# A change to a kernel

A Trainium2 kernel in Tile for eight cores. Each change is traced through the code before it is run; then its result is given, and at the end why.

## The inputs

From the reference program:

~~~python
D_MODEL = 1024
BATCH = 1
SEQ = 1024
DEPTH = 2
GROUP_WIDTH = D_MODEL // 2
D_MIX = 3 * GROUP_WIDTH
BLOCK = 128
RMS_EPS = 1e-6
NEG_INF = -1e30
MLA_HEADS = 8
MLA_NOPE_DIM = 64
MLA_ROPE_DIM = 32
MLA_QK_DIM = MLA_NOPE_DIM + MLA_ROPE_DIM
MLA_V_DIM = 64
MLA_Q_LORA = 256
MLA_KV_LORA = 128
ROPE_THETA = 10000.0
CONV_DIM = GROUP_WIDTH
CONV_WIDTH = 3
SWA_HEADS = 8
SWA_KV_HEADS = 2
SWA_GROUP = SWA_HEADS // SWA_KV_HEADS
SWA_HEAD_DIM = 64
SWA_WINDOW = 128
IN_SPLITS = (
    MLA_Q_LORA, MLA_KV_LORA, MLA_ROPE_DIM, GROUP_WIDTH,
    CONV_DIM, CONV_DIM, CONV_DIM, GROUP_WIDTH,
    SWA_HEADS * SWA_HEAD_DIM, SWA_KV_HEADS * SWA_HEAD_DIM,
    SWA_KV_HEADS * SWA_HEAD_DIM, GROUP_WIDTH,
)
IN_COLS = sum(IN_SPLITS)
kernel_name = "hymba_mla_shortconv_swa_hybrid"
_drawn_inputs = setup_float32
def setup_float32(seed: int = 0) -> dict:
    key = jax.random.key(0)
    ks = jax.random.split(key, 14)
    f32 = jnp.float32
    def nrm(k, shape, scale):
        return jax.random.normal(k, shape, f32) * scale
    def gain(k, n):
        return 1.0 + 0.02 * jax.random.normal(k, (DEPTH, n), f32)
    return {
        "x": jax.random.normal(ks[0], (BATCH, SEQ, D_MODEL), f32),
        "norm_g": gain(ks[1], D_MODEL),
        "w_in": nrm(ks[2], (DEPTH, D_MODEL, IN_COLS), D_MODEL ** -0.5),
        "mla_q_a_norm": gain(ks[3], MLA_Q_LORA),
        "mla_w_qb": nrm(ks[4], (DEPTH, MLA_Q_LORA, MLA_HEADS * MLA_QK_DIM), MLA_Q_LORA ** -0.5),
        "mla_kv_a_norm": gain(ks[5], MLA_KV_LORA),
        "mla_w_kvb": nrm(ks[6], (DEPTH, MLA_KV_LORA, MLA_HEADS * (MLA_NOPE_DIM + MLA_V_DIM)), MLA_KV_LORA ** -0.5),
        "mla_q_norm": gain(ks[7], MLA_QK_DIM),
        "mla_k_norm": gain(ks[8], MLA_QK_DIM),
        "conv_w": nrm(ks[9], (DEPTH, CONV_WIDTH, CONV_DIM), CONV_WIDTH ** -0.5),
        "swa_q_norm": gain(ks[10], SWA_HEAD_DIM),
        "swa_k_norm": gain(ks[11], SWA_HEAD_DIM),
        "swa_sinks": nrm(ks[12], (DEPTH, SWA_HEADS), 0.5),
        "w_out": nrm(ks[13], (DEPTH, D_MIX, D_MODEL), D_MIX ** -0.5),
    }
def setup_float32(seed=0):
    import zlib
    import numpy as np
    out = dict(_drawn_inputs(seed))
    spreads = {}
    factors = {'norm_g': 2.693,
     'mla_q_a_norm': 8.0,
     'mla_kv_a_norm': 8.0,
     'mla_q_norm': 8.0,
     'mla_k_norm': 8.0,
     'swa_q_norm': 8.0,
     'swa_k_norm': 8.0,
     'swa_sinks': 200.0}
    for name, (base, spread) in spreads.items():
        noise = np.random.default_rng([zlib.crc32(name.encode()), seed]).standard_normal(out[name].shape)
        drawn = base * np.exp(spread * noise) if base else spread * noise
        out[name] = __import__('jax').numpy.asarray(drawn.astype(out[name].dtype))
    for name, factor in factors.items():
        out[name] = (out[name] * factor).astype(out[name].dtype)
    return out
def setup_inputs():
    return {k: jnp.asarray(v).astype(jnp.bfloat16) for k, v in setup_float32(0).items()}
~~~

## The kernel

This version passes the check below. Parts that the changes do not touch are left out, as marked.

~~~python
import numpy as np
import ml_dtypes
import concourse.bass as bass
import concourse.tile as tile
from concourse import mybir
from concourse.libnrt import PhysicalAddress, get_dma_mask_from_physical, logical_to_physical_core_id
from concourse.kernels.custom_comms.operand import DstId, remote_transfer
A = mybir.AluOpType
F = mybir.ActivationFunctionType
BF = mybir.dt.bfloat16
H = mybir.dt.float16
F32 = mybir.dt.float32
X = mybir.AxisListType.X
# ... lines 14 to 20 left out
def _tables():
# ... lines 22 to 26 left out
    blk = np.zeros((128, 128), np.float32)
# ... lines 28 to 34 left out
    bias = np.zeros((4, 128, 4, 256), np.float32)
# ... lines 36 to 45 left out
    flag = np.repeat((np.arange(8) >= 2).astype(np.float32), 128)[:, None]
    t["rope"] = np.concatenate([co, co, -si, si, flag], axis=1).astype(np.float32)
    return t
class K:
    pass
def kernel(tc, ins, outs):
# ... lines 52 to 61 left out
    with ExitStack() as es:
        cp = es.enter_context(tc.sbuf_pool(name="const", bufs=1))
        wp = es.enter_context(tc.sbuf_pool(name="w", bufs=1))
        ap_ = es.enter_context(tc.sbuf_pool(name="act", bufs=1))
        sp = es.enter_context(tc.sbuf_pool(name="small", bufs=2))
        pp = es.enter_context(tc.psum_pool(name="ps", bufs=1))
        nc.scalar.preload_act_table_set("natural_log_exp_and_others")
        def psF(shape, dt=F32):
            return pp.tile(shape, dt, name="psF", tag="F", bufs=8)
        x_bf = ap_.tile([128, 1024], BF, name="x_bf")
# ... lines 72 to 77 stand in the diff
        ident16 = cp.tile([128, 128], H, name="ident16")
        nc.vector.tensor_copy(out=ident16[:], in_=ident)
        epst = cp.tile([128, 1], F32, name="epst")
        nc.vector.memset(epst[:], EPS)
        onec = cp.tile([128, 1], BF, name="onec")
        nc.vector.memset(onec[:], 1.0)
        rope = cp.tile([128, 65], F32, name="rope")
        flag = rope[:, 64:65]
        bias = [cp.tile([128, 4, 256], BF, name=f"bias{b}") for b in range(2)]
        W = [K(), K()]
        prev_dma = []
        def wload(out, in_, eng=None):
            d = (eng or nc.sync).dma_start(out=out, in_=in_)
            if len(prev_dma) >= 4:
                tc.add_manual_dep(d.ins, prev_dma[-4].ins.name,
# ... lines 93 to 96 left out
        def load_weights(l, part):
# ... lines 98 to 107 left out
            elif part == 1:
                w.sq = wp.tile([128, 8, 256], BF, name=f"wsq{l}", tag="wsq")
                w.skv = wp.tile([128, 8, 2, 64], BF, name=f"wskv{l}", tag="wskv")
                w.sg = wp.tile([128, 8, 256], BF, name=f"wsg{l}", tag="wsg")
                w.c = wp.tile([128, 8, 4, 256], BF, name=f"wc{l}", tag="wc")
                w.gm = wp.tile([128, 8, 512], BF, name=f"wgm{l}", tag="wgm", bufs=1)
# ... lines 114 to 132 left out
                    ld_gm()
            else:
                w.o = wp.tile([128, 8, 1024], BF, name=f"wo{l}", tag="wo", bufs=2)
                wo = w_out[l].rearrange("(c p) n -> p c n", p=128)
                wod = w_out[l].rearrange("(c q p) n -> p c q n", p=128, q=2)
                for i in range(2):
                    for q in range(2):
# ... lines 140 to 157 stand in the diff
            e.dma_start(out=S_.gc[:, :, 1], in_=ins["mla_k_norm"][:, 0:64].rearrange("l p -> p l"))
            for h in range(2):
                e.dma_start(out=S_.gs[64 * h:64 * h + 64, :, 0], in_=ins["swa_q_norm"].rearrange("l p -> p l"))
                e.dma_start(out=S_.gs[64 * h:64 * h + 64, :, 1], in_=ins["swa_k_norm"].rearrange("l p -> p l"))
            e.dma_start(out=S_.sink[:], in_=ins["swa_sinks"][:, bass.ds(par * 4, 4)].unsqueeze(0)
                        .to_broadcast([128, 2, 4]))
            for l in range(2):
# ... lines 165 to 170 stand in the diff
            cc, ss_ = rope[:, 0:32], rope[:, 32:64]
            gqf = cp.tile([128, 2, 32], F32, name="gqf")
            g.tensor_scalar(out=gqf[:], in0=S_.gq[:], scalar1=sc, scalar2=None, op0=A.mult)
            T4 = cp.tile([128, 2, 4, 32], F32, name="T4")
            for l in range(2):
                for i, src in ((0, gqf), (2, S_.gk)):
# ... lines 177 to 185 stand in the diff
            g.tensor_scalar(out=gcf[:], in0=S_.gc[:, :, 0], scalar1=sc, scalar2=None, op0=A.mult)
            g.tensor_tensor(out=gcol[0:64, :], in0=gcf[:], in1=S_.gc[:, :, 1], op=A.mult)
            gsw = cp.tile([128, 2], F32, name="gsw_")
            g.tensor_scalar(out=gsw[:], in0=S_.gs[:, :, 0], scalar1=0.125, scalar2=None, op0=A.mult)
            gsw2 = cp.tile([128, 2], F32, name="gsw2")
            g.tensor_tensor(out=gsw2[:], in0=gsw[:], in1=S_.gs[:, :, 1], op=A.mult)
            nsink = cp.tile([128, 2, 4], F32, name="nsink")
            for l in range(2):
                g.tensor_scalar(out=nsink[:, l, :].rearrange("p (h m) -> p h m", h=2),
                                in0=S_.sink[:, l, :].rearrange("p (m h) -> p h m", h=2), scalar1=-1.0, scalar2=None,
                                op0=A.mult)
            cwf = cp.tile([128, 2, 2, 3], F32, name="cwf")
            g.tensor_copy(out=cwf[:], in_=S_.cw[:])
# ... lines 199 to 205 stand in the diff
                w.cwf = cwf[:, l]
        def prep_diag(l):
            w = W[l]
            w.dg = cp.tile([128, 2, 3, 128], H, name=f"dg{l}", tag="dg")
            for m in range(2):
                for j in range(3):
                    nc.vector.tensor_scalar(out=w.dg[:, m, j, :], in0=ident16[:], scalar1=w.cwf[:, m, j:j + 1],
                                            scalar2=None, op0=A.mult)
# ... lines 214 to 227 left out
        def rsqrt(out_, in_, scale, bias_ap):
            t = sp.tile(list(in_.shape), F32, name="rs_t", tag=f"rs{in_.shape[-1]}")
            nc.scalar.activation(out=t[:], in_=in_, func=F.Ln, bias=bias_ap, scale=scale)
            nc.scalar.activation(out=out_, in_=t[:], func=F.Exp, scale=-0.5)
        def arms():
            for arm in tc.SwitchCoreId([POOL], n=512):
                me = arm.logical % 8
# ... lines 235 to 239 left out
        def low8(mask):
            bits = [b for b in range(16) if mask >> b & 1]
            assert len(bits) >= 8
            return sum(1 << b for b in bits[:8])
        def pair_send(name, dst, dst_slot, src_of):
            with tc.collective(replica_groups=GROUPS, shared_outs=[dst[:]], sems=1, stream="pair",
                               alternate_barrier_sems=True) as cc:
                for me, target, arm in arms():
                    tr = []
                    for d in range(2):
                        pa, mask = target((me & ~1) | d)
                        mask &= 0x00FF if d == (me & 1) else 0xFF00
                        assert mask.bit_count() == 8
                        tr.append(remote_transfer(dst_ids=[DstId(rid=pa.rid, pnc=pa.pnc)], dma_engine_mask=mask,
# ... lines 254 to 268 stand in the diff
                n = cc.remote_dma_broadcast_einops(dst[:], src[:], remote_sem=cc.sems[0], **pat)
                cc.wait_inc(cc.sems[0], n, acquire=[dst[:]])
        def gate(ps, shape, name):
            xc = ap_.tile(shape, H, name="gxc", tag="gxc", bufs=2)
            nc.vector.tensor_scalar(out=xc[:], in0=ps, scalar1=-40.0, scalar2=None, op0=A.max)
            t = ap_.tile(shape, F32, name="gt", tag="gt", bufs=1)
            nc.scalar.activation(out=t[:], in_=xc[:], func=F.Exp, scale=-1.0)
            nc.scalar.activation(out=t[:], in_=t[:], func=F.Ln, bias=1.0)
            s = ap_.tile(shape, H, name="gs16", tag="gs16", bufs=1)
            nc.scalar.activation(out=s[:], in_=t[:], func=F.Exp, scale=-1.0)
# ... lines 279 to 281 left out
        qkv_s = ap_.tile([128, 8, 258], H, name="qkv_s")
        nc.vector.memset(qkv_s[:, :, 256:258], 1.0)
        kTm = ap_.tile([128, 1024], H, name="kTm")
        nc.vector.memset(kTm[96:97, :], 1.0)
        tpar = nc.tensor.partition_id() % 2
        E_ = mybir.EngineType
        es.enter_context(tc.manual_schedule(engines={E_.PE, E_.Activation, E_.DVE, E_.Pool}))
        def gate_a(ps, shape):
            xc = ap_.tile(shape, H, name="gxc", tag="gxc", bufs=2)
            nc.vector.tensor_scalar(out=xc[:], in0=ps, scalar1=-40.0, scalar2=None, op0=A.max)
            return xc
        def gate_b(xc, shape):
            t = ap_.tile(shape, F32, name="gt", tag="gt", bufs=1)
            nc.scalar.activation(out=t[:], in_=xc[:], func=F.Exp, scale=-1.0)
            nc.scalar.activation(out=t[:], in_=t[:], func=F.Ln, bias=1.0)
            s = ap_.tile(shape, H, name="gs16", tag="gs16", bufs=1)
            nc.scalar.activation(out=s[:], in_=t[:], func=F.Exp, scale=-1.0)
            return s
        def gate_c(xc, s, shape, name):
            g = ap_.tile(shape, H, name=name, tag=name)
            nc.vector.tensor_tensor(out=g[:], in0=xc[:], in1=s[:], op=A.mult)
            return g
        warm = cp.tile([128, 512], H, name="warm")
        nc.vector.memset(warm[:], 0.0)
        def heat(n):
            pw = psF([128, 512])
# ... lines 308 to 313 stand in the diff
            ss = sp.tile([128, 2], F32, name="ss")
            xg_ = ap_.tile([128, 1024], H, name="xg_", tag="xg_")
            for n in range(2):
                sl = slice(n * 512, (n + 1) * 512)
                junk = ap_.tile([128, 512], BF, name="junk", tag="junk")
                nc.scalar.activation(out=junk[:], in_=x_cur[n], func=F.Square, accum_out=ss[:, n:n + 1])
                nc.vector.tensor_tensor(out=xg_[:, sl], in0=x_cur[n], in1=gx[:, l, sl], op=A.mult)
            sst = sp.tile([128, 1], F32, name="sst")
            nc.vector.tensor_tensor(out=sst[:], in0=ss[:, 0:1], in1=ss[:, 1:2], op=A.add)
            r = sp.tile([128, 1], F32, name="r")
# ... lines 324 to 327 left out
            for n in range(2):
                pt = psF([128, 4, 128])
                for k in range(4):
                    nc.tensor.matmul(pt[:, k, :], lhsT=xg_[:, (4 * n + k) * 128:(4 * n + k + 1) * 128], rhs=dr[:],
                                     start=True, stop=True)
                if n == 0:
                    nc.vector.tensor_copy(out=hown[:, 0:4], in_=pt[:])
                else:
                    nc.scalar.copy(out=hown[:, 4:8], in_=pt[:])
            h2 = ap_.tile([128, 2, 8, 128], H, name="h2", tag="h2")
# ... lines 338 to 343 stand in the diff
                for k in range(8):
                    nc.tensor.matmul(pl[:, m, :], lhsT=w.lat[:, k, m * 128:(m + 1) * 128], rhs=hown[:, k, :],
                                     start=(k == 0), stop=(k == 7))
            for m in (2, 0, 1):
                pl_mm(m)
            for k in range(8):
                nc.tensor.matmul(pm[:, 0:32], lhsT=hown[:, k, :], rhs=w.lat[:, k, 384:416],
                                 start=(k == 0), stop=(k == 7))
            lsq = ap_.tile([128, 3, 128], BF, name="lsq", tag="lsq")
            nc.scalar.activation(out=lsq[:], in_=pl[:], func=F.Square)
# ... lines 354 to 357 left out
            pg = None
            if l == 1:
                pg = psF([128, 512])
# ... lines 361 to 368 left out
            pkvs = [psF([128, 4, 128]) for n in range(2)]
# ... lines 370 to 384 left out
            nc.vector.tensor_scalar(out=eq[:], in0=mkr[:, 32:33], scalar1=EPS / 256, scalar2=EPS * EPS, op0=A.mult,
                                    op1=A.add)
            rkv = sp.tile([128, 1], F32, name="rkv")
            rsqrt(rkv[:], mkr[:, 33:34], 1.0 / 128, epst[:])
            kr2 = sp.tile([128, 32], F32, name="kr2")
            skr = sp.tile([128, 1], F32, name="skr")
            nc.scalar.activation(out=kr2[:], in_=mkr[:, 0:32], func=F.Square, accum_out=skr[:])
            sqk = ap_.tile([128, 8, 64], F32, name="sqk", tag="sqk")
            for n in range(2):
                nc.scalar.activation(out=sqk[:, 4 * n:4 * n + 4], in_=pkvs[n][:, :, 0:64], func=F.Square, scale=rkv[:])
# ... lines 395 to 400 stand in the diff
            nc.vector.tensor_tensor(out=ku[:, 0:16], in0=mkr[:, 16:32], in1=w.k2[:, 0:16], op=A.mult)
            nc.vector.tensor_tensor(out=ku[:, 16:32], in0=mkr[:, 0:16], in1=w.k2[:, 16:32], op=A.mult)
            nc.vector.tensor_tensor(out=kt[:], in0=kt[:], in1=ku[:], op=A.add)
            ek = sp.tile([128, 1], F32, name="ek")
            nc.vector.tensor_scalar(out=ek[:], in0=skr[:], scalar1=1.0 / 96, scalar2=EPS, op0=A.mult, op1=A.add)
            q1 = ap_.tile([128, 8, 32], F32, name="q1", tag="q1")
            q2 = ap_.tile([128, 8, 32], F32, name="q2", tag="q2")
            st = sp.tile([128, 16], F32, name="st")
            def qrope(n):
                hs = slice(4 * n, 4 * n + 4)
                nc.vector.tensor_tensor(out=q1[:, hs], in0=pqs[n][:, :, 64:96],
                                        in1=w.t1.unsqueeze(1).to_broadcast([128, 4, 32]), op=A.mult)
                nc.vector.tensor_tensor(out=q2[:, hs, 0:16], in0=pqs[n][:, :, 80:96],
                                        in1=w.t2[:, 0:16].unsqueeze(1).to_broadcast([128, 4, 16]), op=A.mult)
                nc.vector.tensor_tensor(out=q2[:, hs, 16:32], in0=pqs[n][:, :, 64:80],
                                        in1=w.t2[:, 16:32].unsqueeze(1).to_broadcast([128, 4, 16]), op=A.mult)
            qrope(0)
            nc.vector.tensor_reduce(out=st[:, 8:16], in_=sqk[:], axis=X, op=A.add)
            rk = sp.tile([128, 8], F32, name="rk")
            rsqrt(rk[:], st[:, 8:16], 1.0 / 96, ek[:])
            qrope(1)
# ... lines 422 to 430 stand in the diff
                hs = slice(4 * n, 4 * n + 4)
                nc.vector.tensor_tensor(out=qkv_s[:, hs, 96:160], in0=pkvs[n][:, :, 0:64],
                                        in1=rkk[:, hs].unsqueeze(2).to_broadcast([128, 4, 64]), op=A.mult)
            nc.vector.tensor_tensor(out=qkv_s[:, :, 160:192], in0=kt[:].unsqueeze(1).to_broadcast([128, 8, 32]),
                                    in1=rk[:].unsqueeze(2).to_broadcast([128, 8, 32]), op=A.mult)
            nc.vector.tensor_tensor(out=q1[:], in0=q1[:], in1=q2[:], op=A.add)
            for n in range(2):
                hs = slice(4 * n, 4 * n + 4)
                nc.vector.tensor_tensor(out=qkv_s[:, hs, 0:64], in0=pqs[n][:, :, 0:64],
                                        in1=rq[:, hs].unsqueeze(2).to_broadcast([128, 4, 64]), op=A.mult)
            nc.vector.tensor_tensor(out=qkv_s[:, :, 64:96], in0=q1[:],
# ... lines 442 to 447 stand in the diff
                                 rhs=h2[:, :, k, :], start=(k == 0), stop=(k == 7))
            ssk = ap_.tile([64, 256], BF, name="ssk", tag="ssk")
            nc.scalar.activation(out=ssk[:], in_=pk[0:64, 0:256], func=F.Square)
            pv = psF([128, 2, 64])
            for b in range(2):
                for k in range(8):
                    nc.tensor.matmul(pv[:, b, :], lhsT=h2[:, b, k, :], rhs=w.skv[:, k, 1, :], start=(k == 0),
                                     stop=(k == 7))
            nc.tensor.matmul(pk[0:64, 256:512], lhsT=blk[0:64, 0:64], rhs=ssk[:], start=True, stop=True)
            ha = ap_.tile([128, 196], H, name="ha", tag="ha")
            vS = ap_.tile([128, 3, 64], H, name="vS", tag="vS")
            nc.scalar.copy(out=vS[:, 1:3, :], in_=pv[:])
# ... lines 460 to 486 stand in the diff
            nc.vector.tensor_copy(out=ha[:, 192:196].rearrange("p (a b) -> p a b", a=2), in_=U[:, :, 256:258])
# ... lines 488 to 515 stand in the diff
                two = t >= 2
                nm = sp.tile([128, 2], H, name="nm", bufs=4)
                nm2 = sp.tile([128, 2, 2], F32, name="nm2") if two else None
                nms_[t] = nm
                for i in range(2):
                    qb = 2 * t + i
                    d0 = qb * 128
                    for kh in range(1 + two):
                        a = kh * 512
                        n = min(d0 + 128, a + 512) - a
                        ps = psF([128, 512])
# ... lines 527 to 534 left out
                        dst = nm2[:, kh, i:i + 1] if two else nm[:, i:i + 1]
# ... lines 536 to 545 left out
            def sexp(t):
                for jp in range(t + 1):
                    ps = psF([128, 512])
# ... lines 549 to 568 left out
            def pv_mm(t):
                po = psF([128, 2, 66])
                for i in range(2):
                    qb = 2 * t + i
                    for j in range(qb + 1):
                        c0 = 256 if j == 2 * t + 1 else (j % 2) * 256 + i * 128
                        nc.tensor.matmul(po[:, i, :], lhsT=pTs[t, j // 2][:, c0:c0 + 128], rhs=qkv[:, j, 192:258],
                                         start=(j == 0), stop=(j == qb))
                rl = sp.tile([128, 2, 1], F32, name="rl")
                nc.vector.reciprocal(out=rl[:], in_=po[:, :, 64:65])
                nc.vector.tensor_tensor(out=o_s[:, 2 * t:2 * t + 2, :], in0=po[:, :, 0:64],
# ... lines 580 to 586 stand in the diff
            sexp(3)
            smax(1)
            proj_mm(psg, w.sg, (1,))
# ... lines 590 to 729 stand in the diff
                nc.vector.tensor_tensor(out=xr[:, sl], in0=x_cur[n], in1=prt[:, sl], op=A.add)
# ... lines 731 to 739 stand in the diff
                        for me, target, arm in arms():
                            pa, mask = target(0)
                            cc.remote_dma_fused([remote_transfer(
                                dst_ids=[DstId(rid=pa.rid, pnc=pa.pnc)], dma_engine_mask=mask,
                                remote_sem=cc.sems[0].sem, src=x_new[:, sl], dst=xg[:, me, n, :])])
                            if me == 0:
                                tot = 0
# ... lines 747 to 749 left out
                                cc.wait_inc(cc.sems[0], tot, acquire=[xg[:, :, n, :]])
# ... lines 751 to 754 left out
~~~

## The check

Each version is built for the chip and then run in the instruction-level simulator with its race detector on. The run must end, and the outputs must be finite and agree with the reference within bounds. A version can fail by a data race, a semaphore race, a deadlock, NaN or inf, wrong values, a read of memory that it has not written, or a refusal by the build. The simulator fills memory that was never written with NaN and refuses most reads of bytes that still belong to an earlier tile. Tile gives a tile its slot at its first write; tiles of one tag take their slots in the order in which the code first writes them, while other ready work may be reordered; a deadlock over slots is found when the kernel is built.

## Change 1, to the kernel above

~~~diff
--- before.py
+++ after.py
@@ -72,6 +72,10 @@
         nc.sync.dma_start(out=x_bf[:], in_=x_in)
         gx = cp.tile([128, 2, 1024], BF, name="gx")
         nc.scalar.dma_start(out=gx[:, 0, :], in_=ins["norm_g"][0:1, :].to_broadcast([128, 1024]))
+        S_ = K()
+        S_.ga = cp.tile([128, 6], BF, name="ga")
+        nc.scalar.dma_start(out=S_.ga[:, 0:4], in_=ins["mla_q_a_norm"].rearrange("l (c p) -> p (l c)", p=128))
+        nc.scalar.dma_start(out=S_.ga[:, 4:6], in_=ins["mla_kv_a_norm"].rearrange("l p -> p l"))
         c128 = cp.tile([128, 4, 128], BF, name="c128")
         nc.scalar.dma_start(out=c128[:].rearrange("p a b -> p (a b)"), in_=D["c128"][:, :])
         ident, blk, maskq, maskt = (c128[:, i, :] for i in range(4))
@@ -140,18 +144,14 @@
                         wload(w.o[:, 2 * i + q], wod[:, bass.ds(2 + 2 * i + par, 1), q, :].rearrange("p c n -> p (c n)"))
                 for i in range(4):
                     wload(w.o[:, 4 + i], wo[:, i])
-        S_ = K()
         def load_small():
             e = nc.sync
-            S_.ga = cp.tile([128, 6], BF, name="ga")
             S_.gq = cp.tile([128, 2, 32], BF, name="gq")
             S_.gk = cp.tile([128, 2, 32], BF, name="gk")
             S_.gc = cp.tile([64, 2, 2], BF, name="gc")
             S_.cw = cp.tile([128, 2, 2, 3], BF, name="cw")
             S_.gs = cp.tile([128, 2, 2], BF, name="gs")
             S_.sink = cp.tile([128, 2, 4], BF, name="sink")
-            e.dma_start(out=S_.ga[:, 0:4], in_=ins["mla_q_a_norm"].rearrange("l (c p) -> p (l c)", p=128))
-            e.dma_start(out=S_.ga[:, 4:6], in_=ins["mla_kv_a_norm"].rearrange("l p -> p l"))
             e.dma_start(out=S_.gq[:], in_=ins["mla_q_norm"][:, 64:96].unsqueeze(0).to_broadcast([128, 2, 32]))
             e.dma_start(out=S_.gk[:], in_=ins["mla_k_norm"][:, 64:96].unsqueeze(0).to_broadcast([128, 2, 32]))
             e.dma_start(out=S_.gc[:, :, 0], in_=ins["mla_q_norm"][:, 0:64].rearrange("l p -> p l"))
@@ -165,6 +165,12 @@
                 for m in range(2):
                     e.dma_start(out=S_.cw[:, l, m, :],
                                 in_=ins["conv_w"][l][:, bass.ds(m * 128 + par * 256, 128)].rearrange("j p -> p j"))
+        def prep_lat():
+            gaf = cp.tile([128, 2, 3], F32, name="gaf")
+            nc.vector.tensor_copy(out=gaf[:, :, 0:2], in_=S_.ga[:, 0:4].rearrange("p (l c) -> p l c", l=2))
+            nc.vector.tensor_copy(out=gaf[:, :, 2], in_=S_.ga[:, 4:6])
+            for l in range(2):
+                W[l].glf = gaf[:, l, :]
         def prep_small():
             sc = float(96 ** -0.5)
             g = nc.gpsimd
@@ -177,9 +183,6 @@
                     g.tensor_tensor(out=T4[:, l, i, :], in0=src[:, l, :], in1=cc, op=A.mult)
                     g.tensor_tensor(out=T4[:, l, i + 1, 0:16], in0=src[:, l, 16:32], in1=ss_[:, 0:16], op=A.mult)
                     g.tensor_tensor(out=T4[:, l, i + 1, 16:32], in0=src[:, l, 0:16], in1=ss_[:, 16:32], op=A.mult)
-            gaf = cp.tile([128, 2, 3], F32, name="gaf")
-            g.tensor_copy(out=gaf[:, :, 0:2], in_=S_.ga[:, 0:4].rearrange("p (l c) -> p l c", l=2))
-            g.tensor_copy(out=gaf[:, :, 2], in_=S_.ga[:, 4:6])
             gcol = cp.tile([96, 2], F32, name="gcol")
             g.memset(gcol[64:96, :], 1.0)
             gcf = cp.tile([64, 2], F32, name="gcf")
@@ -199,7 +202,6 @@
             for l in range(2):
                 w = W[l]
                 w.t1, w.t2, w.k1, w.k2 = (T4[:, l, i, :] for i in range(4))
-                w.glf = gaf[:, l, :]
                 w.gcol = gcol[:, l:l + 1]
                 w.gsw = gsw2[:, l:l + 1]
                 w.nsink = nsink[:, l, :]
@@ -254,15 +256,16 @@
                                                   remote_sem=cc.sems[0].sem, src=src_of(d), dst=dst_slot(me & 1)))
                     cc.remote_dma_fused(tr)
                 cc.wait_inc(cc.sems[0], 16, acquire=[dst[:]], expected_ns=2500)
-        def one_send(dst, src, to, stream):
+        def one_send(dst, src, to, stream, wide=False):
             with tc.collective(replica_groups=GROUPS, shared_outs=[dst[:]], sems=1, stream=stream,
                                alternate_barrier_sems=True) as cc:
                 for me, target, arm in arms():
                     pa, mask = target(to(me))
+                    assert not wide or mask.bit_count() == 16
                     cc.remote_dma_fused([remote_transfer(
-                        dst_ids=[DstId(rid=pa.rid, pnc=pa.pnc)], dma_engine_mask=low8(mask),
+                        dst_ids=[DstId(rid=pa.rid, pnc=pa.pnc)], dma_engine_mask=mask if wide else low8(mask),
                         remote_sem=cc.sems[0].sem, src=src[:], dst=dst[:])])
-                cc.wait_inc(cc.sems[0], 8, acquire=[dst[:]], expected_ns=2500)
+                cc.wait_inc(cc.sems[0], 16 if wide else 8, acquire=[dst[:]], expected_ns=2500)
         def chip(dst, src, **pat):
             with tc.collective(replica_groups=GROUPS, shared_outs=[dst[:]], sems=1, stream="chip",
                                alternate_barrier_sems=True) as cc:
@@ -308,6 +311,7 @@
             for _ in range(n):
                 nc.tensor.matmul(pw[:], lhsT=warm[:, 0:128], rhs=warm[:], start=True, stop=True)
         heat(10)
+        prep_lat()
         x_cur = [x_bf[:, 0:512], x_bf[:, 512:1024]]
         for l in range(2):
             w = W[l]
@@ -338,6 +342,8 @@
             pair_send("h", h2, lambda s: h2[:, s], lambda d: hown[:])
             if l == 0:
                 prep_small()
+            else:
+                xg = wp.tile([128, 8, 2, 512], BF, name="xg", tag="wo", bufs=2)
             pl = psF([128, 3, 128])
             pm = psF([128, 64])
             def pl_mm(m):
@@ -395,6 +401,9 @@
             sqq = ap_.tile([128, 8, 96], F32, name="sqq", tag="sqq")
             for n in range(2):
                 nc.scalar.activation(out=sqq[:, 4 * n:4 * n + 4], in_=pqs[n][:], func=F.Square)
+            for n in range(2):
+                nc.scalar.activation(out=qkv_s[:, 4 * n:4 * n + 4, 192:256], in_=pkvs[n][:, :, 64:128], func=F.Copy,
+                                     scale=rkv[:])
             kt = sp.tile([128, 32], F32, name="kt")
             ku = sp.tile([128, 32], F32, name="ku")
             nc.vector.tensor_tensor(out=kt[:], in0=mkr[:, 0:32], in1=w.k1, op=A.mult)
@@ -422,9 +431,6 @@
             nc.vector.tensor_reduce(out=st[:, 0:8], in_=sqq[:], axis=X, op=A.add)
             rq = sp.tile([128, 8], F32, name="rq")
             rsqrt(rq[:], st[:, 0:8], 1.0 / 96, eq[:])
-            for n in range(2):
-                nc.scalar.activation(out=qkv_s[:, 4 * n:4 * n + 4, 192:256], in_=pkvs[n][:, :, 64:128], func=F.Copy,
-                                     scale=rkv[:])
             rkk = sp.tile([128, 8], F32, name="rkk")
             nc.vector.tensor_scalar(out=rkk[:], in0=rk[:], scalar1=rkv[:], scalar2=None, op0=A.mult)
             for n in range(2):
@@ -442,6 +448,77 @@
                                     in1=rq[:].unsqueeze(2).to_broadcast([128, 8, 32]), op=A.mult)
             qkv = ap_.tile([128, 8, 258], H, name="qkv", tag="qkv")
             chip(qkv, qkv_s, rearrange="R p S f -> S p R f")
+            def proj_mm(pc, wt, ms=(0, 1)):
+                for m in ms:
+                    for k in range(8):
+                        nc.tensor.matmul(pc[:, m], lhsT=wt[:, k, m * 128:(m + 1) * 128], rhs=h2[:, :, k, :],
+                                         start=(k == 0), stop=(k == 7))
+            def ptile():
+                return psF([128, 2, 2, 128])
+            def fl(pc):
+                return pc[:].rearrange("p m b c -> p m (b c)")
+            yo = ap_.tile([128, 2, 4, 128], H, name="yo", tag="yo")
+            SW = {}
+            def swa1(b):
+                nms = sp.tile([128, 4], F32, name="nms")
+                pss = [psF([128, 2, 256]) for i in range(2)]
+                for i in range(2):
+                    nc.tensor.matmul(pss[i][:], lhsT=ident, rhs=bias[b][:, 2 * i:2 * i + 2, :], start=True, stop=False)
+                for m in range(2):
+                    for i in range(2):
+                        lo = 64 * i
+                        nc.tensor.matmul(pss[i][:, m, :], lhsT=qT2[lo:lo + 64, m, b, :],
+                                         rhs=kT[lo:lo + 64, b * 128:b * 128 + 256], start=False, stop=(m == 1))
+                for i in range(2):
+                    ps = pss[i]
+                    nc.vector.tensor_reduce(out=nms[:, 2 * i:2 * i + 2], in_=ps[:], axis=X, op=A.max, negate=True)
+                nc.vector.tensor_tensor(out=nms[:], in0=nms[:], in1=w.nsink, op=A.min)
+                tmp = sp.tile([128, 4], F32, name="tmps")
+                nc.vector.tensor_tensor(out=tmp[:], in0=nms[:], in1=w.nsink, op=A.subtract)
+                ls = sp.tile([128, 4], F32, name="ls")
+                p = ap_.tile([128, 4, 256], H, name="pswa", tag="pswa")
+                for hh in range(4):
+                    nc.scalar.activation(out=p[:, hh, :], in_=pss[hh // 2][:, hh % 2, :], func=F.Exp,
+                                         bias=nms[:, hh:hh + 1], accum_out=ls[:, hh:hh + 1])
+                es_ = sp.tile([128, 4], F32, name="es_")
+                nc.scalar.activation(out=es_[:], in_=tmp[:], func=F.Exp)
+                SW[b] = (p, ls, es_)
+            def swa1b(b):
+                p, ls, es_ = SW[b]
+                nc.vector.tensor_tensor(out=ls[:], in0=ls[:], in1=es_[:], op=A.add)
+                rls = sp.tile([128, 4], F32, name="rls")
+                nc.vector.reciprocal(out=rls[:], in_=ls[:])
+                dl = ap_.tile([128, 4, 128], H, name="dl", tag="dl")
+                for s in range(4):
+                    nc.vector.tensor_scalar(out=dl[:, s, :], in0=ident16[:], scalar1=rls[:, s:s + 1], scalar2=None,
+                                            op0=A.mult)
+                SW[b] = (p, dl)
+            def swa2(b):
+                p, dl = SW[b]
+                pTs_ = ap_.tile([128, 8, 128], H, name="pTs_", tag="pTs_")
+                for g in range(2):
+                    pt = psF([128, 4, 128])
+                    for i in range(4 * g, 4 * g + 4):
+                        nc.tensor.matmul(pt[:, i % 4, :], lhsT=p[:, i // 2, (i % 2) * 128:(i % 2) * 128 + 128],
+                                         rhs=dl[:, i // 2, :], start=True, stop=True)
+                    if g == 0:
+                        nc.vector.tensor_copy(out=pTs_[:, 0:4], in_=pt[:])
+                    else:
+                        nc.scalar.copy(out=pTs_[:, 4:8], in_=pt[:])
+                SW[b] = pTs_
+            def swa3(b):
+                pTs_ = SW[b]
+                po = psF([128, 2, 128])
+                for hi in range(2):
+                    for m in range(2):
+                        for kb in range(2):
+                            nc.tensor.matmul(po[64 * hi:64 * hi + 64, m, :], lhsT=vS[:, b + kb, :],
+                                             rhs=pTs_[:, 2 * (2 * hi + m) + kb, :], start=(kb == 0), stop=(kb == 1))
+                SW[b] = po
+            def swa4(b):
+                po = SW[b]
+                nc.vector.tensor_tensor(out=yo[:, b, 2:4, :], in0=po[:], in1=gsw[:, :, b * 128:(b + 1) * 128],
+                                        op=A.mult)
             pk = psF([128, 512])
             for k in range(8):
                 nc.tensor.matmul(pk[0:64, 0:256].rearrange("p (a b) -> p a b", a=2), lhsT=w.skv[:, k, 0, :],
@@ -460,27 +537,27 @@
             nc.scalar.copy(out=ha[:, 128:192], in_=pv[:, 1, :])
             rsk = ap_.tile([64, 256], F32, name="rsk", tag="rsk")
             rsqrt(rsk[:], pk[0:64, 256:512], 1.0, epst[0:64, :])
-            def proj_mm(pc, wt, ms=(0, 1)):
-                for m in ms:
-                    for k in range(8):
-                        nc.tensor.matmul(pc[:, m], lhsT=wt[:, k, m * 128:(m + 1) * 128], rhs=h2[:, :, k, :],
-                                         start=(k == 0), stop=(k == 7))
-            def ptile():
-                return psF([128, 2, 2, 128])
-            def fl(pc):
-                return pc[:].rearrange("p m b c -> p m (b c)")
-            U = ap_.tile([128, 2, 260], H, name="U", tag="U")
-            pc2 = ptile()
-            proj_mm(pc2, w.c[:, :, 2, :])
-            csb = ap_.tile([128, 2, 256], H, name="csb", tag="csb")
-            nc.scalar.copy(out=csb[:], in_=fl(pc2))
             kT = ap_.tile([128, 384], H, name="kT", tag="kT")
             for hf in range(2):
                 nc.vector.tensor_tensor(out=kT[64 * hf:64 * hf + 64, 128:384], in0=pk[0:64, 0:256], in1=rsk[:],
                                         op=A.mult)
             nc.vector.tensor_copy(out=ha[:, 0:128], in_=kT[:, 256:384])
-            if l == 1:
-                gmx = gate_a(pg[:], [128, 512])
+            psq = ptile()
+            proj_mm(psq, w.sq)
+            ssq = ap_.tile([128, 2, 256], BF, name="ssq", tag="ssq")
+            nc.scalar.activation(out=ssq[:], in_=fl(psq), func=F.Square)
+            U = ap_.tile([128, 2, 260], H, name="U", tag="U")
+            pc2 = ptile()
+            proj_mm(pc2, w.c[:, :, 2, :])
+            pmq = psF([128, 2, 256])
+            nc.tensor.matmul(pmq[:], lhsT=blk, rhs=ssq[:], start=True, stop=True)
+            rsq_ = ap_.tile([128, 2, 256], F32, name="rsq_", tag="rsq_")
+            rsqrt(rsq_[:].rearrange("p a b -> p (a b)"), pmq[:].rearrange("p a b -> p (a b)"), 1.0, epst[:])
+            qT2 = ap_.tile([128, 2, 2, 128], H, name="qT2", tag="qT2")
+            nc.vector.scalar_tensor_tensor(out=qT2[:].rearrange("p a b c -> p a (b c)"), in0=fl(psq), scalar=w.gsw,
+                                           in1=rsq_[:], op0=A.mult, op1=A.mult)
+            csb = ap_.tile([128, 2, 256], H, name="csb", tag="csb")
+            nc.scalar.copy(out=csb[:], in_=fl(pc2))
             pc0 = ptile()
             proj_mm(pc0, w.c[:, :, 0, :])
             nc.vector.tensor_tensor(out=U[:, :, 2:258], in0=fl(pc0), in1=csb[:], op=A.mult)
@@ -488,28 +565,33 @@
             hl = ap_.tile([128, 196], H, name="hl", tag="hl")
             one_send(hl, ha, lambda me: (me + 2) % 8, "pair")
             if l == 1:
-                gms = gate_b(gmx, [128, 512])
-                gm = gate_c(gmx, gms, [128, 512], "gm")
-            psq = ptile()
-            proj_mm(psq, w.sq)
-            ssq = ap_.tile([128, 2, 256], BF, name="ssq", tag="ssq")
-            nc.scalar.activation(out=ssq[:], in_=fl(psq), func=F.Square)
+                nc.gpsimd.memset(xg[:], 0.0)
+                gmx = gate_a(pg[:], [128, 512])
+            swa1(1)
+            swa1b(1)
             qT = ap_.tile([128, 1024], H, name="qT", tag="qT")
-            for hf in range(2):
+            ptq = psF([128, 1024], H)
+            ptk = psF([128, 1024], H)
+            def tr(dst, c0, b0):
+                for b in range(b0, b0 + 4):
+                    nc.tensor.transpose(dst[0:96, b * 128:(b + 1) * 128], qkv[:, b, c0:c0 + 96], ident16[:])
+            def ev(dst, src, hf, g):
                 cs = slice(hf * 512, (hf + 1) * 512)
-                pt = psF([128, 1024], H)
-                for b in range(4):
-                    nc.tensor.transpose(pt[0:96, b * 128:(b + 1) * 128], qkv[:, 4 * hf + b, 0:96], ident16[:])
-                for b in range(4):
-                    nc.tensor.transpose(pt[0:96, 512 + b * 128:512 + (b + 1) * 128], qkv[:, 4 * hf + b, 96:192],
-                                        ident16[:])
-                nc.vector.tensor_scalar(out=qT[0:96, cs], in0=pt[0:96, 0:512], scalar1=w.gcol, scalar2=None,
-                                        op0=A.mult)
-                nc.scalar.copy(out=kTm[0:96, cs], in_=pt[0:96, 512:1024])
-            pmq = psF([128, 2, 256])
-            nc.tensor.matmul(pmq[:], lhsT=blk, rhs=ssq[:], start=True, stop=True)
-            rsq_ = ap_.tile([128, 2, 256], F32, name="rsq_", tag="rsq_")
-            rsqrt(rsq_[:].rearrange("p a b -> p (a b)"), pmq[:].rearrange("p a b -> p (a b)"), 1.0, epst[:])
+                if g == "q":
+                    nc.vector.tensor_scalar(out=dst[0:96, cs], in0=src[0:96, cs], scalar1=w.gcol, scalar2=None,
+                                            op0=A.mult)
+                elif hf:
+                    nc.vector.tensor_copy(out=dst[0:96, cs], in_=src[0:96, cs])
+                else:
+                    nc.scalar.copy(out=dst[0:96, cs], in_=src[0:96, cs])
+            tr(ptk, 96, 0)
+            tr(ptk, 96, 4)
+            tr(ptq, 0, 4)
+            tr(ptq, 0, 0)
+            ev(kTm, ptk, 0, "k")
+            ev(kTm, ptk, 1, "k")
+            ev(qT, ptq, 1, "q")
+            ev(qT, ptq, 0, "q")
             o_s = ap_.tile([128, 8, 64], H, name="o_s", tag="o_s")
             nms_ = {}
             def smax(t):
@@ -580,7 +662,6 @@
                                         in1=rl[:].to_broadcast([128, 2, 64]), op=A.mult)
             psg = ptile()
             smax(3)
-            qT2 = ap_.tile([128, 2, 2, 128], H, name="qT2", tag="qT2")
             proj_mm(psg, w.sg, (0,))
             smax(2)
             aug(3)
@@ -590,140 +671,77 @@
             aug(2)
             sexp(2)
             smax(0)
+            swa2(1)
             pv_mm(3)
             aug(1)
             sexp(1)
-            nc.vector.scalar_tensor_tensor(out=qT2[:].rearrange("p a b c -> p a (b c)"), in0=fl(psq), scalar=w.gsw,
-                                           in1=rsq_[:], op0=A.mult, op1=A.mult)
+            sgx = gate_a(fl(psg), [128, 2, 256])
+            swa3(1)
             pv_mm(2)
             aug(0)
             sexp(0)
-            sgx = gate_a(fl(psg), [128, 2, 256])
+            sgs = gate_b(sgx, [128, 2, 256])
+            nc.vector.tensor_copy(out=kT[:, 0:128], in_=hl[:, 0:128])
+            nc.vector.tensor_copy(out=vS[:, 0, :], in_=hl[:, 128:192])
+            nc.vector.tensor_scalar(out=U[:, :, 0:2], in0=hl[:, 192:196].rearrange("p (a b) -> p a b", a=2),
+                                    scalar1=flag, scalar2=None, op0=A.mult)
             pv_mm(1)
             pc3 = ptile()
             proj_mm(pc3, w.c[:, :, 3, :], (0,))
             pv_mm(0)
             o_r = ap_.tile([128, 8, 64], H, name="o_r", tag="o_r")
             chip(o_r, o_s, rearrange="R p S f -> S p R f")
-            sgs = gate_b(sgx, [128, 2, 256])
+            swa1(0)
+            gsw = gate_c(sgx, sgs, [128, 2, 256], "gswa")
+            swa4(1)
             proj_mm(pc3, w.c[:, :, 3, :], (1,))
-            nc.vector.tensor_copy(out=kT[:, 0:128], in_=hl[:, 0:128])
-            nc.vector.tensor_copy(out=vS[:, 0, :], in_=hl[:, 128:192])
-            nc.vector.tensor_scalar(out=U[:, :, 0:2], in0=hl[:, 192:196].rearrange("p (a b) -> p a b", a=2),
-                                    scalar1=flag, scalar2=None, op0=A.mult)
+            cgx = gate_a(fl(pc3), [128, 2, 256])
+            cgs = gate_b(cgx, [128, 2, 256])
             if l == 0:
                 prep_diag(0)
-            yo = ap_.tile([128, 2, 4, 128], H, name="yo", tag="yo")
-            SW = {}
-            def swa1(b):
-                nms = sp.tile([128, 4], F32, name="nms")
-                pss = [psF([128, 2, 256]) for i in range(2)]
-                for i in range(2):
-                    ps = pss[i]
-                    nc.tensor.matmul(ps[:], lhsT=ident, rhs=bias[b][:, 2 * i:2 * i + 2, :], start=True, stop=False)
-                    lo = 64 * i
-                    for m in range(2):
-                        nc.tensor.matmul(ps[:, m, :], lhsT=qT2[lo:lo + 64, m, b, :],
-                                         rhs=kT[lo:lo + 64, b * 128:b * 128 + 256], start=False, stop=(m == 1))
-                    nc.vector.tensor_reduce(out=nms[:, 2 * i:2 * i + 2], in_=ps[:], axis=X, op=A.max, negate=True)
-                nc.vector.tensor_tensor(out=nms[:], in0=nms[:], in1=w.nsink, op=A.min)
-                tmp = sp.tile([128, 4], F32, name="tmps")
-                nc.vector.tensor_tensor(out=tmp[:], in0=nms[:], in1=w.nsink, op=A.subtract)
-                ls = sp.tile([128, 4], F32, name="ls")
-                p = ap_.tile([128, 4, 256], H, name="pswa", tag="pswa")
-                for hh in range(4):
-                    nc.scalar.activation(out=p[:, hh, :], in_=pss[hh // 2][:, hh % 2, :], func=F.Exp,
-                                         bias=nms[:, hh:hh + 1], accum_out=ls[:, hh:hh + 1])
-                es_ = sp.tile([128, 4], F32, name="es_")
-                nc.scalar.activation(out=es_[:], in_=tmp[:], func=F.Exp)
-                SW[b] = (p, ls, es_)
-            def swa2(b):
-                p, ls, es_ = SW[b]
-                nc.vector.tensor_tensor(out=ls[:], in0=ls[:], in1=es_[:], op=A.add)
-                rls = sp.tile([128, 4], F32, name="rls")
-                nc.vector.reciprocal(out=rls[:], in_=ls[:])
-                dl = ap_.tile([128, 4, 128], H, name="dl", tag="dl")
-                for s in range(4):
-                    nc.vector.tensor_scalar(out=dl[:, s, :], in0=ident16[:], scalar1=rls[:, s:s + 1], scalar2=None,
-                                            op0=A.mult)
-                pTs_ = ap_.tile([128, 8, 128], H, name="pTs_", tag="pTs_")
-                for g in range(2):
-                    pt = psF([128, 4, 128])
-                    for i in range(4 * g, 4 * g + 4):
-                        nc.tensor.matmul(pt[:, i % 4, :], lhsT=p[:, i // 2, (i % 2) * 128:(i % 2) * 128 + 128],
-                                         rhs=dl[:, i // 2, :], start=True, stop=True)
-                    if g == 0:
-                        nc.vector.tensor_copy(out=pTs_[:, 0:4], in_=pt[:])
-                    else:
-                        nc.scalar.copy(out=pTs_[:, 4:8], in_=pt[:])
-                SW[b] = pTs_
-            def swa3(b):
-                pTs_ = SW[b]
-                po = psF([128, 2, 128])
-                for hi in range(2):
-                    for m in range(2):
-                        for kb in range(2):
-                            nc.tensor.matmul(po[64 * hi:64 * hi + 64, m, :], lhsT=vS[:, b + kb, :],
-                                             rhs=pTs_[:, 2 * (2 * hi + m) + kb, :], start=(kb == 0), stop=(kb == 1))
-                nc.vector.tensor_tensor(out=yo[:, b, 2:4, :], in0=po[:], in1=gsw[:, :, b * 128:(b + 1) * 128],
-                                        op=A.mult)
-            swa1(1)
-            gsw = gate_c(sgx, sgs, [128, 2, 256], "gswa")
             pc1 = ptile()
-            proj_mm(pc1, w.c[:, :, 1, :], (0,))
-            swa2(1)
-            cgx = gate_a(fl(pc3), [128, 2, 256])
-            proj_mm(pc1, w.c[:, :, 1, :], (1,))
-            swa1(0)
-            swa3(1)
-            cgs = gate_b(cgx, [128, 2, 256])
+            proj_mm(pc1, w.c[:, :, 1, :])
+            swa1b(0)
             py = psF([128, 2, 256])
             for m in range(2):
                 for j in range(3):
                     nc.tensor.matmul(py[:, m, :], lhsT=w.dg[:, m, j, :], rhs=U[:, m, j:j + 256], start=(j == 0),
                                      stop=(j == 2))
+            sgc = gate_c(cgx, cgs, [128, 2, 256], "sgc")
+            gb = ap_.tile([128, 2, 256], H, name="gb", tag="gb")
+            nc.vector.tensor_tensor(out=gb[:], in0=fl(pc1), in1=sgc[:], op=A.mult)
+            swa2(0)
+            for m in range(2):
+                nc.vector.tensor_tensor(out=yo[:, :, m, :], in0=py[:, m, :].rearrange("p (b c) -> p b c", b=2),
+                                        in1=gb[:, m, :].rearrange("p (b c) -> p b c", b=2), op=A.mult)
             if l == 0:
                 pg = psF([128, 512])
                 gm_mm(0, 8)
-            swa2(0)
-            sgc = gate_c(cgx, cgs, [128, 2, 256], "sgc")
-            gb = ap_.tile([128, 2, 256], H, name="gb", tag="gb")
-            nc.vector.tensor_tensor(out=gb[:], in0=fl(pc1), in1=sgc[:], op=A.mult)
-            for m in range(2):
-                nc.vector.tensor_tensor(out=yo[:, :, m, :], in0=py[:, m, :].rearrange("p (b c) -> p b c", b=2),
-                                        in1=gb[:, m, :].rearrange("p (b c) -> p b c", b=2), op=A.mult)
+                gmx = gate_a(pg[:], [128, 512])
+            gms = gate_b(gmx, [128, 512])
             swa3(0)
+            swa4(0)
+            gm = gate_c(gmx, gms, [128, 512], "gm")
+            ym = ap_.tile([128, 512], H, name="ym", tag="ym")
+            nc.vector.tensor_tensor(out=ym[:], in0=o_r[:].rearrange("p a b -> p (a b)"), in1=gm[:], op=A.mult)
             prt = ap_.tile([128, 1024], H, name="prt", tag="prt")
             oth = ap_.tile([128, 1024], H, name="oth", tag="oth")
+            pps = [psF([128, 512]) for n in range(2)]
+            for cs in ((0, 1), (2, 3)):
+                for n in range(2):
+                    sl = slice(n * 512, (n + 1) * 512)
+                    for c in cs:
+                        nc.tensor.matmul(pps[n][:], lhsT=yo[:, bass.ds(1 - tpar, 1), c, :].rearrange("p a b -> p (a b)"),
+                                         rhs=w.o[:, c, sl], start=(c == 0), stop=(c == 3))
             for n in range(2):
                 sl = slice(n * 512, (n + 1) * 512)
-                pp_ = psF([128, 512])
-                for c in range(4):
-                    nc.tensor.matmul(pp_[:], lhsT=yo[:, bass.ds(1 - tpar, 1), c, :].rearrange("p a b -> p (a b)"),
-                                     rhs=w.o[:, c, sl], start=(c == 0), stop=(c == 3))
-                nc.scalar.copy(out=oth[:, sl], in_=pp_[:])
-            one_send(prt, oth, lambda me: me ^ 1, "pair")
-            if l == 0:
-                gmx = gate_a(pg[:], [128, 512])
-                gms = gate_b(gmx, [128, 512])
-                gm = gate_c(gmx, gms, [128, 512], "gm")
-            ym = ap_.tile([128, 512], H, name="ym", tag="ym")
-            nc.vector.tensor_tensor(out=ym[:], in0=o_r[:].rearrange("p a b -> p (a b)"), in1=gm[:], op=A.mult)
-            pout = [psF([128, 512]) for n in range(2)]
-            for n in range(2):
-                sl = slice(n * 512, (n + 1) * 512)
-                for c in range(4):
-                    nc.tensor.matmul(pout[n][:], lhsT=yo[:, bass.ds(tpar, 1), c, :].rearrange("p a b -> p (a b)"),
-                                     rhs=w.o[:, c, sl], start=(c == 0), stop=False)
+                nc.scalar.copy(out=oth[:, sl], in_=pps[n][:])
+            one_send(prt, oth, lambda me: me ^ 1, "pair", wide=True)
             pt = psF([128, 4, 128], H)
             for i in range(4):
                 nc.tensor.transpose(pt[:, i, :], ym[:, i * 128:(i + 1) * 128], ident16[:])
             ymT = ap_.tile([128, 4, 128], H, name="ymT", tag="ymT")
             nc.vector.tensor_copy(out=ymT[:], in_=pt[:])
-            if l == 1:
-                xg = wp.tile([128, 8, 2, 512], BF, name="xg", tag="wc")
-                for i in range(8):
-                    nc.vector.memset(xg[:, i], 0.0)
             xr = ap_.tile([128, 1024], F32, name="xr", tag="xr")
             for n in range(2):
                 sl = slice(n * 512, (n + 1) * 512)
@@ -731,9 +749,13 @@
             x_new = ap_.tile([128, 1024], F32 if l == 0 else BF, name=f"x_new{l}", tag="x_new")
             for n in range(2):
                 sl = slice(n * 512, (n + 1) * 512)
+                po_ = psF([128, 512])
                 for c in range(4):
-                    nc.tensor.matmul(pout[n][:], lhsT=ymT[:, c, :], rhs=w.o[:, 4 + c, sl], start=False, stop=(c == 3))
-                nc.vector.tensor_tensor(out=x_new[:, sl], in0=pout[n][:], in1=xr[:, sl], op=A.add)
+                    nc.tensor.matmul(po_[:], lhsT=yo[:, bass.ds(tpar, 1), c, :].rearrange("p a b -> p (a b)"),
+                                     rhs=w.o[:, c, sl], start=(c == 0), stop=False)
+                for c in range(4):
+                    nc.tensor.matmul(po_[:], lhsT=ymT[:, c, :], rhs=w.o[:, 4 + c, sl], start=False, stop=(c == 3))
+                nc.vector.tensor_tensor(out=x_new[:, sl], in0=po_[:], in1=xr[:, sl], op=A.add)
                 if l == 1:
                     with tc.collective(replica_groups=GROUPS, shared_outs=[xg[:, :, n, :]], sems=1, stream="fin",
                                        alternate_barrier_sems=True) as cc:
~~~

### Trace

1. The hunks, in the diff's order.
 - `S_` and `S_.ga` (cp, [128,6] BF) move to the top. Their two loads go from `nc.sync` to `nc.scalar`.
 - `load_small` loses `ga`. `prep_lat` is new: `gaf` is written by two DVE copies, then `W[l].glf` is set. `prep_small` loses the Pool copies into `gaf` and `w.glf`.
 - `one_send` gains `wide`: a full mask and a wait of 16 in place of 8.
 - `prep_lat()` is called after `heat(10)`.
 - `xg` moves from tag "wc" to tag "wo" (bufs=2). Its memset moves from DVE to Pool, after the `hl` send.
 - The V columns 192:256 of `qkv_s` are written earlier on ACT.
 - The `swa*` helpers move up. `swa1b` and `swa4` are split off, and the matmuls of `swa1` interleave two banks.
 - `psq`, `pmq` and `qT2` come before `csb`. The transposes now use `ptk` and `ptq`, evacuated in halves.
 - The gates, the halo copies, conv and `yo` are reordered. `pps` replaces `pp_`, and `po_` replaces `pout`.

2. `gaf`. `prep_lat` reads `S_.ga[:, 0:4]` and `S_.ga[:, 4:6]`, and both loads precede it in the code. The output `gaf[:, :, 0:2]` is [128,2,2] and the input rearranges to [128,2,2]. `gaf[:, :, 2]` and `ga[:, 4:6]` are both [128,2]. The copies are SBUF to SBUF on DVE, which is legal. `W = [K(), K()]` exists before the loop, so `W[l].glf` lands on the object that `w = W[l]` returns. The reads of `glf` are in lines left out inside the loop, after `prep_lat()`. In `prep_small` no other line names `gaf`. The scalar queue is HWDGE like sync and casts nothing here (BF to BF), so the loads suit it.

3. `wide`. `assert not wide or mask.bit_count() == 16` runs for `to(me) = me ^ 1`. Is the mask 16 bits? In `pair_send` the peer's mask ANDed with 0xFF00 has 8 bits, and a core's own mask ANDed with 0x00FF has 8. The low half of the peer's mask is not shown; `arms` lines 235 to 239 are left out. The printed lines neither prove nor refute 16 bits. If the assert holds, each core receives one transfer on 16 engines. Each engine posts one increment, so the semaphore reaches 16 and the wait of 16 needs all of them. `pair_send` already waits for 16 (8+8) on the same stream, so mixing 8 and 16 there brings no new kind of value. The order on "pair" stays h, hl, prt. An unseen mask is left as a risk.

4. `xg` in "wo". `w.o` is 8·1024·2 = 16384 bytes per partition, and `xg` is 8·2·512·2 = 16384, so the slot does not grow. The tag holds wo0, wo1 and xg over two slots. Does the third wait on something later? The last readers of wo0 are the `po_` matmuls of l=0. They precede the memset, which is in l=1 after `one_send(hl...)`. The call that loads wo1 is left out. If it precedes the memset, xg takes wo0's slot; if it follows, xg takes the second slot and wo1 can still take wo0's. Neither order waits on a later reader of wo1, since wo0 is free in both. The name is bound in the `else` branch before use, and `nc.gpsimd.memset` on SBUF is legal. The fin collective names `xg[:, :, n, :]` in `shared_outs`, and the memset precedes it in the code. The Pool queue waits only for PE work of l=0, so no cycle forms.

5. V columns. `qkv_s[:, 4n:4n+4, 192:256]` reads `pkvs` and `rkv`. `rsqrt(rkv[:], ...)` stands above the `sqk` activations, so it precedes the read. `pkvs` stays live for its DVE read either way. In l=1 the write must wait for the l=0 chip send of `qkv_s`; that dependence is on an earlier instruction, and Tile tracks it.

6. `swa1(1)` early. For b=1 the keys are `kT[..., 128:384]`, written from `pk` and `rsk` above; columns 0:128 are not read. `qT2` is written above as well. In `swa3(1)`, `vS[:, b + kb, :]` is blocks 1 and 2, written by `vS[:, 1:3, :]`. For b=0, `kT[:, 0:128]` and `vS[:, 0, :]` are copied from `hl` after `sgs`, before `swa1(0)` and `swa3(0)`. `U[:, :, 0:2]` is written there too, before `py` reads `U[:, m, j:j+256]`. The closures see `kT`, `vS` and `gsw` as kernel variables bound before each call: `gsw = gate_c(...)` stands just ahead of `swa4(1)`.

7. `swa1` banks. Both bias matmuls start their own bank (2·256 fp32 = 2 KiB). Then the order is (m0,i0), (m0,i1), (m1,i0), (m1,i1). Could one group's start clear another's bits? The starts are in different banks, and no start follows in either. Row tiles 0 and 64 overlap in time, but i=0 writes `pss[0]` and i=1 writes `pss[1]`. The Trainium skill, page PSUM, forbids different row tiles in one bank at the same time; here each half-array row tile keeps its own bank. The bias matmul uses all rows, so it overlaps either tile's rows.

8. `ptk` and `ptq`: 1024·2 = 2 KiB, a bank each. `tr(ptk, 96, 0)` and `tr(ptk, 96, 4)` fill all eight blocks of 128 columns, and `tr(ptq, 0, 4)` and `tr(ptq, 0, 0)` do the same. Each output run is 128 elements, even and aligned, as 2-byte transposes need. Then ACT reads `ptk` columns 0:512 and DVE reads 512:1024, in one bank. Unordered, that would be a collision by the page PSUM, reads against reads included. Tile, however, serialises two engines on one bank of a tensor, so that closes. `qT` and `kTm` rows 0:96 receive all 1024 columns, and `kTm` row 96 was set once at the top.

9. PSUM slots, tag F, 8 buffers, in l=1 (the heavier case). `pg` is live at the `pk` phase: pg, pk, pv make 3. After `kT`: pg, psq, pc2, pmq make 4. `pc0` comes after psq, pmq and pc2 are read: 2. `gate_a(pg)` precedes `swa1(1)`, which holds 2. ptq and ptk: 2. psg plus the four `smax` score tiles: 5. `psg` is freed by `sgx`, then `swa3(1)`'s `po` lives to `swa4(1)`. With a `pv_mm` tile, or pc3 and two `pss`, that makes at most 4. py, pc1 and the two `pt` of `swa2`: 4. pps: 2. The tile use of `aug` is left out, but the margin is several slots. No wait over slots closes into a cycle.

10. Gate tags. gxc has bufs=2. In l=1 the order is gmx, sgx, then cgx. `cgx` needs `sgx` released; its last reader is `gsw = gate_c(sgx, ...)`, ahead of `cgx = gate_a`. In l=0 gmx follows `sgc`, so a slot is free. gs16 has bufs=1: sgs is read by `gsw` before cgs is written; cgs is read by `sgc` before gms; gms is read by `gm`. gt is local to `gate_b`. Each release precedes the next first write in code order.

11. Single-buffer `dl`, `pswa` and `pTs_`. `swa1b(1)` writes dl and `swa2(1)` reads it along with p. `swa1(0)` and `swa1b(0)` come later. `swa3(1)` reads pTs_ before `swa2(0)` writes it. No read falls behind the next owner. `ls` accumulates four columns before `swa1b` adds `es_`.

12. Output. `yo` columns 2:4 come from `swa4(1)` and `swa4(0)`, and columns 0:2 from the conv products, all before `pps`. For each n, the c order is 0,1 then 2,3 in the bank's own group, starting at c=0 and stopping at c=3. `po_` adds four `yo` terms and four `ymT` terms, the same sum as `pout`. `xr` reads `prt` after the send. `ym` reads `gm` and `o_r`, both earlier in the code. `qT2` has in0 in PSUM and in1 in SBUF, so only one tensor input is from PSUM.

13. Weighing. No printed line yields a failure. The riskiest new access is the ACT and DVE pair on bank `ptk`, closed by Tile's bank tracking. Next is `swa1(1)` before the halo, closed by `b * 128:b * 128 + 256` with b=1. The open point is the 16-bit mask assert, whose deciding lines are left out; its failure would be a refusal at build. The forecast is a pass.

Verdict before the run: it passes the check (chance of passing: 80 in 100).

### Result

The version passed the check.

## Why change 1 passed

A near version deadlocked:

~~~text
concourse.bass_interp.DeadlockException: Deadlock detected!
Tile x_new1_4829 (needed by I-4840, InstTensorTensor from kernel.py::756) is waiting for a slot of tag 'x_new' of pool 'act' (bufs=1); all of that tag's slots are held by x_new0_2549.
If the tiles on a line above must be live at the same time, raise bufs= for their tag or give some of them another tag.
Core 0, ins I-4845, BassTileSwitchBlock from kernel.py::235 deadlocked waiting for instruction I-4840, InstTensorTensor from kernel.py::756 to complete in instruction I-4845
[cut]
~~~

From that version to this one:

~~~diff
--- before.py
+++ after.py
@@ -744,4 +744,7 @@
             nc.vector.tensor_copy(out=ymT[:], in_=pt[:])
             xr = ap_.tile([128, 1024], F32, name="xr", tag="xr")
+            for n in range(2):
+                sl = slice(n * 512, (n + 1) * 512)
+                nc.vector.tensor_tensor(out=xr[:, sl], in0=x_cur[n], in1=prt[:, sl], op=A.add)
             x_new = ap_.tile([128, 1024], F32 if l == 0 else BF, name=f"x_new{l}", tag="x_new")
             for n in range(2):
@@ -753,5 +756,4 @@
                 for c in range(4):
                     nc.tensor.matmul(po_[:], lhsT=ymT[:, c, :], rhs=w.o[:, 4 + c, sl], start=False, stop=(c == 3))
-                nc.vector.tensor_tensor(out=xr[:, sl], in0=x_cur[n], in1=prt[:, sl], op=A.add)
                 nc.vector.tensor_tensor(out=x_new[:, sl], in0=po_[:], in1=xr[:, sl], op=A.add)
                 if l == 1:
~~~

Change 1 rewrites the output loop beside a tight slot. `x_new` takes the default one buffer of pool `act`, tag "x_new", so x_new1 can get its slot only once every read of x_new0 is done. In layer 1 `x_cur` must be read from x_new0: the line that rebinds it is left out, but the message says x_new0 holds the slot, and the two versions differ only in where the `xr` add, which reads `x_cur` and `prt`, stands.

The passing version reads both halves in `in0=x_cur[n], in1=prt[:, sl]`, in a loop of its own ahead of x_new's first write. So both reads come earlier on DVE, whose order `manual_schedule` fixes as the code's.

The near version put that add inside the output loop. At n=0 DVE then reaches the x_new1 write (I-4840) while the read of `x_cur[1]` is due only at n=1, behind it on the same queue. The write waits for the slot, and the slot for a read that cannot issue. Core 0's switch block I-4845 waits on I-4840, a follow-on. The message gives the slot rule; the code gives the order.

The near version yields no program, so nothing reaches a chip. Of the other risks, the ACT and DVE reads of `ptk` are ordered by Tile's bank tracking.

The trace in hindsight. The forecast was right. Steps 6, 8 and 10 close most of the risks of the reordering. The output hazard was missed: step 12 notes only that "`xr` reads `prt` after the send" and leaves out the single `x_new` slot and the `x_cur` reads that must precede it.

Step 4 is false in "the Pool queue waits only for PE work of l=0": Pool also issues the sends through `SwitchCoreId([POOL])`, among them the `hl` send of layer 1, which reads `ha`, written by ACT and DVE in that layer. Its finding stands, as none of that waits on the memset.

Step 3 rested on a left-out mask; the pass settles that the 16-bit assert holds. Steps 2, 4 and 9 also lean on left-out lines.

To carry over. When a loop that writes a single-buffered tile is rewritten on an engine with fixed order, check that every read of the tag's previous tile, including those under another name such as `x_cur`, is issued before the new tile's first write.
